# A change to a kernel

A Trainium2 kernel in Tile. Each change is traced through the code before it is run; then its result is given, and at the end why.

## The inputs

From the reference program:

~~~python
D_MODEL = 1024
BATCH = 1
SEQ = 256
DEPTH = 1
MEM_LEN = 256
DA_HEADS = 4
DA_HEAD_DIM = 64
DA_V_DIM = 2 * DA_HEAD_DIM
DA_QK_WIDTH = DA_HEADS * 2 * DA_HEAD_DIM
DA_WIDTH = DA_HEADS * DA_V_DIM
RW_HEADS = 4
RW_HEAD_DIM = 64
RW_WIDTH = RW_HEADS * RW_HEAD_DIM
RW_DECAY_LORA = 64
RW_AAA_LORA = 64
RW_GATE_LORA = 128
RW_COLS = 3 * RW_WIDTH + RW_DECAY_LORA + RW_AAA_LORA + RW_GATE_LORA
MEM_HEADS = 4
MEM_HEAD_DIM = 64
MEM_WIDTH = MEM_HEADS * MEM_HEAD_DIM
D_MIX = DA_WIDTH + RW_WIDTH + MEM_WIDTH
D_IN = 2 * DA_QK_WIDTH + DA_WIDTH + RW_COLS + MEM_WIDTH
Q_BLOCK = 128
N_GROUPS = 4
EXPERTS_PER_GROUP = 4
N_EXPERTS = N_GROUPS * EXPERTS_PER_GROUP
TOP_K_IN_GROUP = 2
D_EXPERT = 512
RMS_EPS = 1e-6
RW_GN_EPS = 64e-5
MASK_VALUE = -1e30
DEPTH_2 = 2
HEAD_DIM = 64
N_HEADS = D_MODEL // HEAD_DIM
A_HEADS = N_HEADS // 2
A_BRANCHES = ((128, 1), (512, 4), (2048, 16))
B_HEADS = N_HEADS - A_HEADS
B_Q_RANK = D_MODEL // 4
IDX_HEADS = 8
IDX_DIM = 32
TOPK_MAX = 256
def setup_inputs(seed=0):
    out = dict(first_inputs(seed))
    for name, value in second_inputs(seed + 1).items():
        if name != "x":
            out[name + "_2"] = value
    return out
def setup_inputs(seed=0):
    import zlib
    import numpy as np
    out = dict(_drawn_inputs(seed))
    spreads = {}
    factors = {'da_lambda_q2': 2.722,
     'da_lambda_k2': 22.514,
     'rw_w2': 22.561,
     'rw_k_k': 23.313,
     'rw_k_a': 3.92,
     'rw_gn_w': 18.435,
     'rw_gn_b': 29.231,
     'mem_norm': 7.357,
     'mem_q_norm': 7.652,
     'mem_k_norm': 8.0,
     'b_group_router': 15.965,
     'b_expert_router': 30.75,
     'final_g_2': 23.823,
     'hyb_cq_g_2': 49.007,
     'swa_sinks_2': 11.321,
     'da_q_norm': 8.0,
     'da_k_norm': 5.717,
     'da_lambda_q1': 46.376,
     'da_lambda_k1': 64.0,
     'da_subln': 6.274,
     'ffn_norm': 6.031,
     'norm_g_2': 2.695,
     'rel_bias_table_2': 3.867}
    for name, (base, spread) in spreads.items():
        noise = np.random.default_rng([zlib.crc32(name.encode()), seed]).standard_normal(out[name].shape)
        drawn = base * np.exp(spread * noise) if base else spread * noise
        out[name] = jnp.asarray(drawn.astype(out[name].dtype))
    for name, factor in factors.items():
        out[name] = (out[name] * factor).astype(out[name].dtype)
    return out
~~~

## The kernel

This version passes the check below. Parts that the changes do not touch are left out, as marked.

~~~python
import itertools
import math
from contextlib import ExitStack, contextmanager
import numpy as np
import concourse.bacc as _bacc
import concourse.bass as bass
import concourse.tile as _tile
from concourse import mybir
from concourse.bass_utils import run_bass_kernel_spmd as _run
F32 = mybir.dt.float32
F32R = mybir.dt.float32r
BF16 = mybir.dt.bfloat16
I32 = mybir.dt.int32
# ... lines 14 to 19 left out
T = 256
# ... lines 21 to 23 left out
class Net:
    def __init__(self, ctx, tc, I):
        self.ctx, self.tc, self.nc, self.I = ctx, tc, tc.nc, I
        nc = self.nc
        self.const = ctx.enter_context(tc.tile_pool(name="const", bufs=1))
        self.wk = ctx.enter_context(tc.tile_pool(name="wk", bufs=2))
        self.dram = ctx.enter_context(tc.tile_pool(name="dram", bufs=1, space=DRAM))
        self.raw0 = ctx.enter_context(tc.tile_pool(name="raw0", bufs=RAW))
# ... lines 32 to 38 left out
    def banks(self, **count):
        self.nbank = count
        with self.tc.tile_pool(name=self.nm("pp"), bufs=1, space=PSUM) as self.pp:
# ... lines 42 to 50 left out
    def setup(self):
        nc = self.nc
        self.ident = self.const.tile([128, 128], F32, name="ident")
# ... lines 54 to 56 left out
        self.mhalf = self.const.tile([128, 1], F32, name="mhalf")
        nc.gpsimd.memset(self.mhalf, -0.5)
        self.cols = self.const.tile([128, NCOL], F32, name="cols")
        nc.scalar.dma_start(self.cols, self.I["cols"])
# ... lines 61 to 66 left out
        r = next(self.ring).tile([128, 4096], F32, name=self.nm("raw"), tag="raw")
# ... lines 68 to 72 left out
        hi = self.wsp.tile([128, 1024], F32R, name=self.nm("wh"), tag="wh")
# ... lines 74 to 87 left out
    def prep(self, h, gain):
        nc = self.nc
        xh = self.wk.tile([128, 8, T], F32R, name=self.nm("xh"), tag="xh", bufs=1)
        xl = self.wk.tile([128, 8, T], F32R, name=self.nm("xl"), tag="xl", bufs=1)
        rs = []
        for t in range(2):
            for a in range(2):
# ... lines 95 to 102 left out
                dh = xh[:, a * 4:a * 4 + 4, t * 128:(t + 1) * 128]
                nc.scalar.copy(dh, xf)
                nc.vector.tensor_sub(xl[:, a * 4:a * 4 + 4, t * 128:(t + 1) * 128], xf, dh.bitcast(F32))
# ... lines 106 to 109 left out
        return xh, xl, rs
    def proj2(self, w, ncol, xh, xl, first):
# ... lines 112 to 115 left out
        def one(t, k):
# ... lines 117 to 119 left out
            self.mm3(out[t][:, :ncol], (xh[:, k, ts], xl[:, k, ts]), (hi[:, s], lo[:, s]), k == 0, k == 7)
# ... lines 121 to 134 left out
                pools += [st.enter_context(self.tc.tile_pool(name=self.nm("raw"), bufs=extra))] * extra
# ... lines 136 to 140 left out
    def phase(self):
        with self.tc.tile_pool(name=self.nm("ph"), bufs=2) as p:
            self.ph = p
# ... lines 144 to 146 left out
    def ffn(self, h, idx):
        nc = self.nc
        xh, xl, rs = self.prep(h, f"ffn_g{idx}")
        hh = self.ph.tile([128, 22, T], F32R, name=self.nm("hh"), tag="hh", bufs=1)
        hl = self.ph.tile([128, 22, T], F32R, name=self.nm("hl"), tag="hl", bufs=1)
        wsrc = self.I[f"ffn{idx}"]
        for j in range(6):
            n = 512 if j < 5 else 256
            if j < 5:
                wg = self.load(wsrc[2 * j])
                g = self.proj2(wg, 512, xh, xl, j == 0)
                wu = self.load(wsrc[2 * j + 1])
                u = self.proj2(wu, 512, xh, xl, j == 0)
            else:
                wgu = self.load(wsrc[10])
                g = self.proj2(wgu[:, :2048], 256, xh, xl, False)
                u = self.proj2(wgu[:, 2048:], 256, xh, xl, False)
            for t in range(2):
                s = self.ph.tile([128, 512], F32, name=self.nm("s"), tag="s")
                nc.scalar.activation(s[:, :n], g[t][:, :n], AF.Silu, scale=rs[t])
                m = self.ph.tile([128, 512], F32, name=self.nm("m"), tag="m")
# ... lines 168 to 173 left out
                nc.scalar.copy(dh, p3)
                nc.vector.tensor_sub(hl[:, 4 * j:4 * j + n // 128, t * 128:(t + 1) * 128], p3, dh.bitcast(F32))
        y = [[self.acc(), self.acc()] for _ in range(2)]
        hn = h
        for b in range(6):
            nk = 4 if b < 5 else 2
            wd = self.load(wsrc[11 + b][:, :nk * 1024])
            parts = [self.split(wd[:, i * 1024:(i + 1) * 1024]) for i in range(nk)]
            def one(t, i, a):
                k = 4 * b + i
                ts = slice(t * 128, (t + 1) * 128)
                s = slice(a * 512, (a + 1) * 512)
                self.mm3(y[t][a], (hh[:, k, ts], hl[:, k, ts]), (parts[i][0][:, s], parts[i][1][:, s]), k == 0, k == 21)
            if b < 5:
                for i in range(nk):
                    for t in range(2):
                        for a in range(2):
                            one(t, i, a)
            else:
                for t in range(2):
                    for a in range(2):
                        for i in range(nk):
                            one(t, i, a)
                        s = slice(a * 512, (a + 1) * 512)
# ... lines 198 to 211 stand in the diff
        src = bass.AP(v.tensor, v.offset + h0 * BL, [[1, 128], [BL, 4], [1, T]])
        self.nc.scalar.dma_start(b, src)
        return b
    def row_bc(self, cols):
        nc = self.nc
        ps = self.trp()
        for t in range(2):
            nc.tensor.transpose(ps[:, t * 128:(t + 1) * 128], cols[t].to_broadcast([128, 128]), self.ident)
        bc = self.wk.tile([128, T], F32, name=self.nm("bc"), tag="bc", bufs=2)
        nc.scalar.copy(bc, ps[:, :T])
        return bc
    def by_k(self, w, n, nk=8):
        kk = 1024 // n
        ps = [self.split(w[:, k * n:min(k + kk, nk) * n]) for k in range(0, nk, kk)]
        def get(k, c0, c1):
            hi, lo = ps[k // kk]
            s = slice((k % kk) * n + c0, (k % kk) * n + c1)
            return hi[:, s], lo[:, s]
        return get
    def by_col(self, w, c, nk=8):
        hi, lo = self.split(w[:, c * nk * 128:(c + 1) * nk * 128])
        def get(k, c0, c1):
            return hi[:, k * 128 + c0:k * 128 + c1], lo[:, k * 128 + c0:k * 128 + c1]
        return get
    def projT(self, get, xh, xl, nk=8, c0=0):
        ps = self.acc()
        for k in range(nk):
            self.mm3(ps[:, :T], get(k, c0, c0 + 128), (xh[:, k, :], xl[:, k, :]), k == 0, k == nk - 1)
        return ps
    def projN(self, get, c0, n, xh, xl):
        out = [self.acc(), self.acc()]
        for k in range(8):
            for t in range(2):
                ts = slice(t * 128, (t + 1) * 128)
                self.mm3(out[t][:, :n], (xh[:, k, ts], xl[:, k, ts]), get(k, c0, c0 + n), k == 0, k == 7)
        return out
    def attn_scores(self, qT, kT, biases, sink=None, raw=False):
        nc, wk = self.nc, self.ph
        out, dens = [], []
        for e in range(2):
            r = slice(64 * e, 64 * e + 64)
            ps = self.acc()
            nc.tensor.matmul(ps[:, 0:128], qT[r, 0:128], kT[r, 0:128], start=True, stop=True)
            nc.tensor.matmul(ps[:, 128:384], qT[r, 128:256], kT[r, :], start=True, stop=True)
# ... lines 256 to 274 left out
    def attn_out(self, s2, v, vcol, oh, ol, j):
        nc, wk = self.nc, self.ph
# ... lines 277 to 287 left out
        nc.scalar.copy(oh[:, j, :], po[:, :T])
        nc.vector.tensor_sub(ol[:, j, :], po[:, :T], oh[:, j, :].bitcast(F32))
# ... lines 290 to 296 left out
    def out_proj(self, wsrc, oh, ol, h):
# ... lines 298 to 300 left out
        for b in range(2):
            wd = self.load(wsrc[b])
            parts = [self.split(wd[:, i * 1024:(i + 1) * 1024]) for i in range(4)]
            def one(t, i, a):
# ... lines 305 to 307 left out
                self.mm3(y[t][a], (oh[:, k, ts], ol[:, k, ts]), (parts[i][0][:, s], parts[i][1][:, s]), k == 0, k == 7)
# ... lines 309 to 321 left out
    def o_tiles(self):
        return [self.ph.tile([128, 8, T], F32R, name=self.nm("o" + c), tag="o" + c, bufs=1) for c in "hl"]
    def evac_rows(self, ps, bc, scale, tag, bufs):
        x = self.ph.tile([128, T], F32, name=self.nm(tag), tag=tag, bufs=bufs)
        self.nc.vector.scalar_tensor_tensor(x, ps[:, :T], scale, bc, OP.mult, OP.mult)
# ... lines 327 to 329 left out
    def swa(self, h):
        nc = self.nc
        W = self.I["swa"]
        xh, xl, rs = self.prep(h, "swa_g")
        bc = self.row_bc(rs)
        w0 = self.load(W[0])
        kT = [self.evac_rows(self.projT(self.by_col(w0, i), xh, xl), bc, 1.0, "kT", 2) for i in range(2)]
        v = self.natural(self.projN(self.by_col(w0, 2), 0, 128, xh, xl), 128, rs, "vs")
        oh, ol = self.o_tiles()
        raws, bias = {}, {}
        def first(j):
# ... lines 341 to 343 left out
            if c == 0:
                raws[g] = self.load(W[1 + g])
            qT = self.evac_rows(self.projT(self.by_col(raws[g], c), xh, xl), bc, 0.125, "qT", 2)
            return self.attn_scores(qT, kT[g], [self.head_bias(bias[0], 2 * (j % 2) + e) for e in range(2)],
                                    self.col("sinks", 2 * j, 2))
        self.staggered(8, first, lambda j, s2: self.attn_out(s2, v, [64 * (j // 4)] * 2, oh, ol, j))
        return self.out_proj(W[3:5], oh, ol, h)
    def natural(self, ps, n, rs, tag):
        out = []
        for t in range(2):
            x = self.sb([n], tag) if tag in ("dq", "dk", "dv", "mq", "mkv") else self.ph.tile(
# ... lines 355 to 358 left out
    def hyb(self, h):
        nc, wk = self.nc, self.ph
        W = self.I["hyb"]
# ... lines 362 to 365 left out
        xh, xl, rs = self.prep(h, "hyb_g")
        bc = self.row_bc(rs)
        w0 = self.load(self.I["hyb_c"])
        cw = self.natural(self.projN(self.by_k(w0, 264), 0, 264, xh, xl), 264, rs, "cw")
        kiT = self.evac_rows(self.projT(self.by_col(w0[:, 8 * 264:], 0), xh, xl), bc, 1.0, "kiT", 1)
        wq = self.load(self.I["hyb_q"])
# ... lines 372 to 430 left out
        oh, ol = self.o_tiles()
        va = self.natural(self.projN(self.by_k(self.load(W[0]), 512), 0, 512, xh, xl), 512, rs, "va")
        raws, bias = {}, {}
        def first_a(j):
            if j % 2 == 0:
                raws[0] = self.load(W[1 + j // 2])
                bias[0] = self.load_bias(2 * j)
            c = 2 * (j % 2)
            qT = self.evac_rows(self.projT(self.by_col(raws[0], c), xh, xl), bc, 0.125, "qa", 2)
            kT = self.evac_rows(self.projT(self.by_col(raws[0], c + 1), xh, xl), bc, 1.0, "ka", 2)
            return self.attn_scores(qT, kT, [self.head_bias(bias[0], c + e) for e in range(2)])
        self.staggered(4, first_a, lambda j, s2: self.attn_out(s2, va, [128 * j, 128 * j + 64], oh, ol, j))
        vb = self.natural(self.projN(self.by_k(self.load(W[3]), 512), 0, 512, xh, xl), 512, rs, "va")
        def first_b(j):
            if j == 0:
                raws[0] = self.load(W[4])
            if j % 2 == 0:
                bias[0] = self.load_bias(8 + 2 * j)
            kT = self.evac_rows(self.projT(self.by_col(raws[0], j), xh, xl), bc, 1.0, "ka", 2)
            bb = []
            for e in range(2):
                t = wk.tile([128, 384], F32, name=self.nm("bb"), tag="bb", bufs=3)
                for (b, sl, _), hb in zip(blocks, self.head_bias(bias[0], 2 * (j % 2) + e)):
                    nc.gpsimd.tensor_tensor(t[:, sl], hb, madd[:, sl], OP.add)
                bb.append((t[:, :128], t[:, 128:]))
            return self.attn_scores(qb[j], kT, bb)
        self.staggered(4, first_b, lambda j, s2: self.attn_out(s2, vb, [128 * j, 128 * j + 64], oh, ol, 4 + j))
        return self.out_proj(W[5:7], oh, ol, h)
    def mixers(self, x):
        nc, wk = self.nc, self.ph
# ... lines 461 to 472 stand in the diff
        v = nat(2, "dv")
        qm = self.natural(self.projN(self.by_k(self.load(self.I["win_m"]), 256), 0, 256, xh, xl), 256, rs, "mq")
        m = next(self.ring).tile([128, 4096], F32, name=self.nm("mem"), tag="raw")
        mem = [m[:, :D], m[:, D:2 * D]]
        for t in range(2):
            nc.sync.dma_start(mem[t], self.I["mem"][t * 128:(t + 1) * 128])
        mh, ml, ms = self.prep(mem, "mem_g")
# ... lines 480 to 486 stand in the diff
            for t in range(2):
                nc.tensor.transpose(ps[:, j * 256 + t * 128:j * 256 + t * 128 + 128],
                                    Y[:, 4 * t + 2 * j:4 * t + 2 * j + 2, :], self.ident)
        p3 = ps.rearrange("p (j t) -> p j t", j=2)
        nc.scalar.copy(oh[:, 4:6, :], p3)
        nc.vector.tensor_sub(ol[:, 4:6, :], p3, oh[:, 4:6, :].bitcast(F32))
        return self.out_proj(self.I["wout"], oh, ol, x)
    def k1(self, name, i=0, n=None):
        o, w = COLS1[name]
        return self.c1[:, o + i:o + i + (w if n is None else n)]
    def sb(self, shape, tag, bufs=1, cls="a"):
        n = int(np.prod(shape))
        for size, count in CLASSES[cls]:
            if n <= size:
                t = self.ph.tile([128, size], F32, name=self.nm(tag), tag=f"{cls}{size}", bufs=count)[:, :n]
                if len(shape) == 2:
                    return t.rearrange("p (a b) -> p a b", a=shape[0])
                if len(shape) == 3:
                    return t.rearrange("p (a b c) -> p a b c", a=shape[0], b=shape[1])
                return t
    def rwkv_inputs(self, W, xh, xl, bc):
        nc = self.nc
        out = [self.sb([2, T], "mix", cls="r") for _ in range(4)]
        for i in range(8):
            if i % 4 == 0:
                raw = self.load(W[i // 4])
            ps = self.projT(self.by_col(raw, i % 4), xh, xl)
            cur = self.sb([T + 1], "cur", cls="r")
            nc.gpsimd.memset(cur[:, 0:1], 0.0)
            nc.vector.tensor_tensor(cur[:, 1:], ps[:, :T], bc, OP.mult)
            d = self.sb([T], "shd", cls="r")
            nc.vector.tensor_sub(d, cur[:, :T], cur[:, 1:])
            nc.vector.scalar_tensor_tensor(out[i // 2][:, i % 2, :], d, self.k1("mu", i, 1), cur[:, 1:],
                                           OP.mult, OP.add)
        return out
    def rwkv(self, rw):
        nc = self.nc
        sb = lambda shape, tag, bufs=1: self.sb(shape, tag, cls="r")
        mm, tr = nc.tensor.matmul, nc.tensor.transpose
        r, k, v = rw[0], rw[1], rw[2]
        xwa, xg = rw[3][:, 0, :], rw[3][:, 1, :]
        wa2, g2 = self.k1("wa2"), self.k1("g2")
# ... lines 529 to 532 left out
        nc.vector.tensor_scalar(half[:, 0:6], self.k1("wa0k"), 0.5, None, OP.mult)
# ... lines 534 to 536 left out
        for t in range(2):
            mm(gps[:, t * 256:t * 256 + 256], xg[:, t * 128:t * 128 + 128], g2, start=True, stop=True)
# ... lines 539 to 542 left out
        for hp in range(2):
            nc.vector.tensor_scalar(kk[:, hp, :], k[:, hp, :], self.k1("kk_g", hp, 1), None, OP.mult)
            nc.scalar.activation(sq[:, hp, :], kk[:, hp, :], AF.Square)
            for t in range(2):
                mm(ssp[:, t * 4 + hp * 2:t * 4 + hp * 2 + 2], sq[:, hp, t * 128:t * 128 + 128], self.k1("bsel"),
# ... lines 548 to 557 left out
        for hp in range(2):
            zp, ap = self.rkb(), self.rkb()
            mm(zp[:, :T], wa2[0:64, hp * 128:hp * 128 + 128], xwa[0:64], start=True, stop=True)
            mm(ap[:, :T], wa2[64:128, hp * 128:hp * 128 + 128], xwa[64:128], start=True, stop=True)
# ... lines 562 to 564 left out
            S, A, K = sg[:, hp, :], a[:, hp, :], kk[:, hp, :]
# ... lines 566 to 572 left out
            nc.vector.tensor_tensor_scan(wx.rearrange("p c t -> p (c t)"), dec.rearrange("p c t -> p (c t)"),
                                         self.k1("reset"), 0.0, OP.mult, OP.add)
# ... lines 575 to 577 left out
            nc.scalar.activation(A, ap[:, :T], AF.Tanh, bias=half[:, 2 + hp:3 + hp], scale=0.5)
            nc.vector.tensor_tensor(K, ip[:, :T], K, OP.mult)
            nc.vector.tensor_scalar(S, A, -1.0, half[:, 4 + hp:5 + hp], OP.add, OP.mult)
            nc.vector.tensor_scalar(A, A, -0.5, -0.5, OP.mult, OP.add)
# ... lines 582 to 584 left out
            nc.vector.tensor_tensor(A, A, K, OP.mult)
            nc.vector.tensor_tensor(c4(nb[:, hp, :]), c4(A), IW, OP.mult)
            nc.vector.tensor_tensor(c4(kt[:, hp, :]), c4(kn[:, hp, :]), IW, OP.mult)
            nc.vector.scalar_tensor_tensor(bo[:, hp, :], r[:, hp, :], self.k1("rk_g", hp, 1), kn[:, hp, :],
                                           OP.mult, OP.mult)
        tiles = lambda z: [z[:, 0, :], z[:, 1, :]]
# ... lines 591 to 593 left out
        for t in range(2):
            for hp in range(2):
                mm(bp[:, t * 4 + hp * 2:t * 4 + hp * 2 + 2], bon[hp][:, t * 128:t * 128 + 128], self.k1("bsel"),
# ... lines 597 to 599 left out
        maskkr = self.k1("maskkr").unsqueeze(1).to_broadcast([128, 4, 128])
# ... lines 601 to 613 left out
        m64 = lambda name, n=8: self.k1(name).unsqueeze(1).to_broadcast([128, n, 64])
# ... lines 615 to 632 left out
        def chunk_mm(ps, lhsT, rhs, n=64, more=None, half=None):
# ... lines 634 to 642 left out
        ps = self.rkb()
# ... lines 644 to 646 left out
        N0T, X, XT = sb([8, 64], "N0T"), sb([8, 64], "X"), sb([8, 64], "XT")
# ... lines 648 to 686 left out
        for par in range(2):
# ... lines 688 to 701 left out
            nc.vector.tensor_tensor(MT[:, par::2], pm.rearrange("p (t h) c -> p t h c", t=2),
                                    self.k1("eye").unsqueeze(1).unsqueeze(1).to_broadcast([128, 2, 2, 64]), OP.add)
# ... lines 704 to 708 left out
        ps = self.rkb()
        p3 = chunk_mm(ps, CR[:, :, 64:], Vn, more=(NR[:, :, 64:], Uv))
        Y = sb([8, 64], "Y")
        nc.scalar.copy(Y, p3)
        S = [None, DW[:, 0]]
# ... lines 714 to 724 left out
        for e in range(2):
# ... lines 726 to 732 left out
            yv = Y.rearrange("p (i e) c -> p i e c", e=2)
# ... lines 734 to 736 left out
        nc.vector.tensor_reduce(mean, Y, AX.X, OP.add)
        nc.vector.tensor_scalar(mean, mean, 1.0 / 64, None, OP.mult)
        b64 = lambda z: z.unsqueeze(2).to_broadcast([128, 8, 64])
        nc.vector.tensor_tensor(Y, Y, b64(mean), OP.subtract)
        sq = sb([8, 64], "Ysq")
        nc.scalar.activation(sq, Y, AF.Square, scale=0.125)
# ... lines 743 to 745 left out
        nc.vector.tensor_tensor(Y, Y, b64(var), OP.mult)
        row = lambda name: self.k1(name).rearrange("p (h c) -> p h c", h=4).unsqueeze(1).to_broadcast([128, 2, 4, 64])
        y4 = Y.rearrange("p (t h) c -> p t h c", t=2)
        nc.vector.tensor_tensor(y4, y4, row("gn_w"), OP.mult)
        nc.gpsimd.tensor_tensor(Vn, Vn, b64(bonus), OP.mult)
        nc.vector.tensor_tensor(y4, y4, row("gn_b"), OP.add)
        nc.vector.tensor_tensor(Y, Y, Vn, OP.add)
        nc.vector.tensor_tensor(Y, Y, g.rearrange("p t (h c) -> p (t h) c", h=4), OP.mult)
        return Y
    def head_norm(self, x, nh, out, eps=1e-6):
        nc = self.nc
        sq = self.sb([512], "hsq", 1)
        n = nh * 64
        nc.scalar.activation(sq[:, :n], x, AF.Square, scale=0.125)
        ss = self.sb([8], "hss", 2)
        v = lambda z: z.rearrange("p (h c) -> p h c", c=64)
        nc.vector.tensor_reduce(ss[:, :nh], v(sq[:, :n]), AX.X, OP.add)
        self.rstd(ss[:, :nh], eps, out=ss[:, :nh])
        nc.vector.tensor_tensor(v(out), v(x), ss[:, :nh].unsqueeze(2).to_broadcast([128, nh, 64]), OP.mult)
    def heads_T(self, xs, nj, gain, scale, tag):
        nc = self.nc
        out = self.sb([nj, T], tag, 1)
        for t in range(2):
            self.head_norm(xs[t], 2 * nj, xs[t])
            ps = self.trp()
            for j in range(nj):
                nc.tensor.transpose(ps[:, j * 128:j * 128 + 128], xs[t][:, j * 128:j * 128 + 128], self.ident)
            nc.vector.tensor_scalar(out[:, :, t * 128:t * 128 + 128],
# ... lines 774 to 781 stand in the diff
            nc.gpsimd.affine_select(dist[:, sl], dist[:, sl], pattern=[[-1, n]], compare_op=OP.is_ge, fill=1.0e33,
                                    base=128 * b, channel_multiplier=1)
# ... lines 784 to 795 stand in the diff
            bias = sb([384], "dbias", 2)
            nc.vector.tensor_scalar(bias, dist, -(2.0 ** (-8.0 * (h + 1) / 4)), None, OP.mult)
            bb = (bias[:, 0:128], bias[:, 128:])
            s, den = self.attn_scores(qT[:, h], kT[:, h], [bb, bb], raw=True)
            nc.vector.tensor_scalar(den[1], den[1], nlam, None, OP.mult)
            for b, sl in parts:
                nc.vector.tensor_scalar(s[1][:, sl], s[1][:, sl], den[1][:, b:b + 1], None, OP.mult)
                nc.vector.scalar_tensor_tensor(s[0][:, sl], s[0][:, sl], den[0][:, b:b + 1], s[1][:, sl],
                                               OP.mult, OP.add)
            return s[0]
        def second(h, s):
            pt = self.trp()
            for i in range(3):
                nc.tensor.transpose(pt[:, i * 128:(i + 1) * 128], s[:, i * 128:(i + 1) * 128], self.ident)
            pT = sb([384], "pT", 2)
            nc.scalar.copy(pT, pt[:, :384])
            hs = slice(128 * h, 128 * h + 128)
            if h == 0:
                po[:] = [self.acc(), self.acc()]
            nc.tensor.matmul(po[0][:, hs], pT[:, 0:128], v[0][:, hs], start=True, stop=True)
            nc.tensor.matmul(po[1][:, hs], pT[:, 128:256], v[0][:, hs], start=True, stop=False)
            nc.tensor.matmul(po[1][:, hs], pT[:, 256:384], v[1][:, hs], start=False, stop=True)
        self.staggered(4, first, second)
        for t in range(2):
            o = sb([512], "do", 1)
# ... lines 821 to 832 left out
            nc.vector.tensor_scalar(xf, ps.rearrange("p (h t) -> p h t", h=4), self.k1("subln"),
                                    1.0 - (0.8 - 0.6 * math.exp(0.0)), OP.mult, OP.mult)
            ts = slice(t * 128, t * 128 + 128)
            nc.scalar.copy(oh[:, 0:4, ts], xf)
            nc.vector.tensor_sub(ol[:, 0:4, ts], xf, oh[:, 0:4, ts].bitcast(F32))
    def mem_attn(self, qm, mkv, oh, ol):
        nc, sb = self.nc, self.sb
        qT = self.heads_T(qm, 2, self.k1("memq_g"), 0.125, "mqT")
        kT = self.heads_T([m[:, :256] for m in mkv], 2, self.k1("memk_g"), 1.0, "mkT")
        def first(j):
            out = []
            for e in range(2):
# ... lines 845 to 848 left out
                for t in range(2):
                    sl = slice(t * 256, t * 256 + 256)
                    nc.tensor.matmul(ps[:, sl], qT[r, j, t * 128:t * 128 + 128], kT[r, j, :], start=True, stop=True)
# ... lines 852 to 854 left out
                    nc.scalar.activation(s[:, sl], ps[:, sl], AF.Exp, bias=nm[:, t:t + 1], accum_out=den[:, t:t + 1])
                nc.vector.reciprocal(den, den)
                for t in range(2):
                    sl = slice(t * 256, t * 256 + 256)
                    nc.vector.tensor_scalar(s[:, sl], s[:, sl], den[:, t:t + 1], None, OP.mult)
                out.append(s)
            return out
        def second(j, s2):
            po = self.acc()
            for e in range(2):
                r = slice(64 * e, 64 * e + 64)
                pt = self.trp()
                for kb in range(2):
                    for t in range(2):
                        nc.tensor.transpose(pt[:, kb * 256 + t * 128:kb * 256 + t * 128 + 128],
                                            s2[e][:, t * 256 + kb * 128:t * 256 + kb * 128 + 128], self.ident)
                pT = sb([512], "mpT", 2)
                nc.scalar.copy(pT, pt)
                c = 256 + 128 * j + 64 * e
                for kb in range(2):
                    nc.tensor.matmul(po[r, :T], mkv[kb][:, c:c + 64], pT[:, kb * 256:kb * 256 + 256],
                                     start=kb == 0, stop=kb == 1)
            nc.scalar.copy(oh[:, 6 + j, :], po[:, :T])
            nc.vector.tensor_sub(ol[:, 6 + j, :], po[:, :T], oh[:, 6 + j, :].bitcast(F32))
        self.staggered(2, first, second)
# ... lines 880 to 887 stand in the diff
                  for n in ("rh", "rl"))
        rw = ck("router").rearrange("p (k n) -> p k n", k=8)
        nc.scalar.copy(rh, rw)
        nc.gpsimd.tensor_tensor(rl, rw, rh.bitcast(F32), OP.subtract)
        xh, xl, rs = self.prep(h, "moe_g")
        L = st([2, 20], "L")
        ps = self.trp()
        for k in range(8):
            self.mm3(ps[:20, :T], (rh[:, k, :], rl[:, k, :]), (xh[:, k, :], xl[:, k, :]), k == 0, k == 7)
        lt = wk.tile([128, 512], F32, name="lt", tag="es", bufs=1)[:, :T]
        nc.scalar.copy(lt[:20], ps[:20, :T])
        ps = self.trp()
        for t in range(2):
            tr(ps[:, t * 32:t * 32 + 20], lt[:20, t * 128:(t + 1) * 128], self.ident[:20, :20])
            nc.vector.scalar_tensor_tensor(L[:, t, :], ps[:, t * 32:t * 32 + 20], rs[t], ck("rbias"), OP.mult, OP.add)
        nh = [wk.tile([128, D], F32R, name=self.nm("nh"), tag="nh", bufs=2) for _ in range(2)]
        nl = [wk.tile([128, D], F32R, name=self.nm("nl"), tag="nl", bufs=2) for _ in range(2)]
        self.moe_rows = (nh, nl)
        for t in range(2):
            for a in range(2):
                s = slice(a * 512, a * 512 + 512)
                xn = wk.tile([128, 512], F32, name=self.nm("xn"), tag="yf", bufs=2)
                nc.scalar.activation(xn, h[t][:, s], AF.Copy, scale=rs[t])
                nc.scalar.copy(nh[t][:, s], xn)
                nc.gpsimd.tensor_tensor(nl[t][:, s], xn, nh[t][:, s].bitcast(F32), OP.subtract)
        tt, red = nc.vector.tensor_tensor, nc.vector.tensor_reduce
        bc = lambda z, *s: z.to_broadcast([128] + list(s))
        key = ck("key4").unsqueeze(1)
        def first_max(x, tag):
            m, eq, km = st([2, 1], tag + "m"), st([2, 4], tag + "e"), st([2, 1], tag + "k")
            red(m, x, AX.X, OP.max)
            tt(eq, x, bc(m, 2, 4), OP.is_equal)
            tt(eq, eq, bc(key, 2, 4), OP.mult)
            red(km, eq, AX.X, OP.max)
            o = st([2, 4], tag + "o")
            tt(o, bc(key, 2, 4), bc(km, 2, 4), OP.is_equal)
# ... lines 924 to 927 left out
        tt(ge, gl, bc(gm, 2, 4), OP.subtract)
# ... lines 929 to 932 left out
        tt(el4, L[:, :, 4:20].rearrange("p t (g e) -> p t g e", g=4), bc(og.unsqueeze(3), 2, 4, 4), OP.mult)
# ... lines 934 to 941 left out
        ogb = bc(og.unsqueeze(3), 2, 4, 4)
        tt(Mk, bc(gm4.unsqueeze(2), 2, 4, 4), ogb, OP.mult)
        M2, G2 = Mk.rearrange("p t g e -> p t (g e)"), G.rearrange("p t g e -> p t (g e)")
        ps = self.trp()
# ... lines 946 to 948 left out
        pos = st([2, 16], "pos")
        p3 = ps[:, 0:32].rearrange("p (t e) -> p t e", t=2)
        nc.vector.scalar_tensor_tensor(pos, p3, 1.0, M2, OP.add, OP.mult)
        nc.vector.tensor_scalar(pos, pos, -1.0, None, OP.add)
        iota = ck("iota").unsqueeze(1)
        def places(q):
            P = wk.tile([128, 2, 256], F32R, name=self.nm("P"), tag="P", bufs=2)
            for t in range(2):
                tt(P[:, t, :].rearrange("p (e s) -> p e s", e=4), bc(pos[:, t, 4 * q:4 * q + 4].unsqueeze(2), 4, 64),
                   bc(iota, 4, 64), OP.is_equal)
            return P
        def gather(q, P):
            xe = self.wk.tile([128, 8, 256], F32, name=self.nm("xe"), tag="xh" if q % 2 == 0 else "xl", bufs=1)
            for k in range(0, 8, 2):
# ... lines 963 to 972 left out
                else:
                    nc.vector.tensor_tensor(xe[:, k:k + 2, :], ps.rearrange("p (k s) -> p k s", k=2),
                                            bc(self.col("moe_g", k, 2).unsqueeze(2), 2, 256), OP.mult)
# ... lines 976 to 986 left out
        tt(gw, o1, bc(w1, 2, 4), OP.mult)
        tt(o2, o2, bc(ex, 2, 4), OP.mult)
        tt(gw, gw, o2, OP.add)
        tt(G, bc(gw.unsqueeze(2), 2, 4, 4), ogb, OP.mult)
        over = wk.tile([128, 2, 16], F32, name="over", tag="over", bufs=1)
        nc.vector.scalar_tensor_tensor(over, pos, float(SLOTS), G2, OP.is_ge, OP.mult)
        big = st([2], "big")
        nc.vector.tensor_reduce(big[:, 0:1], pos.rearrange("p t e -> p (t e)"), AX.X, OP.max)
        tb = self.trp()
        tr(tb[:1, :128], big[:, 0:1], self.ident)
        flag = wk.tile([1, 2], I32, name="flag", tag="flag", bufs=1)
# ... lines 998 to 1001 left out
        W = self.I["moe"]
        y = [[self.acc(), self.acc()] for _ in range(2)]
        def first(p):
# ... lines 1005 to 1009 left out
            for b in range(4):
                w = self.load(W[6 * p + b])
# ... lines 1012 to 1043 left out
        def second(p, kept):
            hT, PT, gate = kept
            po = [self.trp(), self.trp()]
            for b in range(2):
                w = self.load(W[6 * p + 4 + b])
# ... lines 1049 to 1075 left out
    def moe_overflow(self, h):
# ... lines 1077 to 1080 left out
        with tc.If(n >= SLOTS):
            with tc.tile_pool(name="over", bufs=1) as p:
# ... lines 1083 to 1095 left out
                with tc.For_i(0, 8) as pair:
                    for e in range(2):
                        w = []
                        for b in range(6):
                            wj = p.tile([128, 2048], F32, name=f"ow{e}{b}", tag=f"ow{b}")
                            src = self.I["moe"][bass.ds(pair * 6 + b, 1)].rearrange("a p n -> (a p) n")
# ... lines 1102 to 1105 left out
                        for t in range(2):
# ... lines 1107 to 1114 left out
                            hd = p.tile([128, 512], F32, name=f"oh{e}{t}", tag="oh")
# ... lines 1116 to 1131 left out
                                                               OP.mult, OP.add)
    def final(self, h, out):
        nc, wk = self.nc, self.ph
        fg = wk.tile([128, D], F32, name="fg", bufs=1)
        nc.scalar.dma_start(fg, self.I["final_g"])
        for t in range(2):
            sq = wk.tile([128, D], F32, name=self.nm("fsq"), tag="fsq")
            ss = self.wk.tile([128, 1], F32, name=self.nm("ss"), tag="ss", bufs=4)
            nc.scalar.activation(sq, h[t], AF.Square, scale=1.0 / 32, accum_out=ss)
            r = self.rstd(ss, 1e-6)
            nc.vector.scalar_tensor_tensor(sq, h[t], r, fg, OP.mult, OP.mult)
            nc.sync.dma_start(out[t * 128:(t + 1) * 128], sq)
    def run(self, out):
        nc = self.nc
        h = self.new_h()
        for t in range(2):
            nc.sync.dma_start(h[t], self.I["x"][t * 128:(t + 1) * 128])
        with self.banks(acc=4, tr=2, rk=2), self.weights(0, 3), self.phase():
            h = self.mixers(h)
        with self.banks(acc=6, tr=2), self.phase():
            with self.weights(5, 0):
                h = self.moe(h)
            ahead = [self.load(self.I["ffn0"][i]) for i in range(RAW)]
            self.moe_overflow(h)
# ... lines 1156 to 1162 stand in the diff
            for i in (1, 2):
                with self.phase():
                    h = self.ffn(h, i)
            with self.phase():
                h = self.swa(h)
            with self.phase():
                h = self.ffn(h, 3)
            with self.phase():
                self.final(h, out)
SLOTS = 64
COLSM = {}
NCM = 0
for _n, _w in (("router", 160), ("rbias", 20), ("key4", 4), ("iota", 64), ("tri", 128), ("ones", 128)):
    COLSM[_n] = (NCM, _w)
    NCM += _w
COLS = {}
NCOL = 0
CLASSES = {"r": ((8, 8), (128, 2), (260, 4), (512, 14), (1024, 5)),
           "a": ((8, 12), (128, 1), (260, 2), (384, 3), (512, 9), (1024, 2))}
BL = 384
def _add(name, n):
    global NCOL
    COLS[name] = (NCOL, n)
    NCOL += n
for _i in range(4):
    _add(f"ffn_g{_i}", 8)
_add("hyb_g", 8)
_add("cq_g", 2)
for _n in ("attn_g", "mem_g", "moe_g"):
    _add(_n, 8)
_add("swa_g", 8)
_add("sinks", 16)
# ... lines 1195 to 1201 stand in the diff
    NC1 += _w
def _blk(w, c0, n):
    k = w.shape[0] // 128
    return w[:, c0:c0 + n].reshape(k, 128, n).transpose(1, 0, 2).reshape(128, k * n)
def _cols(*ws):
    return np.concatenate([_blk(w, c, 128) for w in ws for c in range(0, w.shape[1], 128)], 1)
def pack_ffn(w1, w3, w2):
    out = []
    for j in range(5):
        out.append(_blk(w1, 512 * j, 512))
        out.append(_blk(w3, 512 * j, 512))
    out.append(np.concatenate([_blk(w1, 2560, 256), _blk(w3, 2560, 256)], 1))
    for b in range(5):
        out.append(_blk(w2[512 * b:512 * b + 512], 0, 1024))
    last = _blk(w2[2560:], 0, 1024)
    out.append(np.concatenate([last, np.zeros_like(last)], 1))
    return np.ascontiguousarray(np.stack(out))
def bias_const():
    d = np.arange(BL) - 127
    df = np.maximum(d, 1).astype(np.float32)
    big = 16 + (np.log(df / np.float32(16)) / np.float32(math.log(128.0)) * np.float32(16)).astype(np.int32)
    bucket = np.where(d < 16, np.maximum(d, 0), np.minimum(big, 31))
    onehot = (bucket[None, :] == np.arange(32)[:, None]).astype(np.float32)
    c = (d <= 128).astype(np.int32) + (d % 4 == 0) + (d % 16 == 0)
    ok = d >= 0
    rows = np.empty((32, BL), np.float32)
    rows[:8] = np.where(ok & (c > 0), np.log(np.maximum(c, 1).astype(np.float32)), -1e30)
    rows[8:16] = np.where(ok, 0.0, -1e30)
    rows[16:] = np.where(ok & (d <= 127), 0.0, -1e30)
    return onehot, rows
def colvec(v):
    return np.asarray(v).reshape(-1, 128).T
def cols1(X):
    c = np.zeros((128, NC1), np.float32)
    def put(name, arr):
        o, n = COLS1[name]
        arr = np.asarray(arr)
        if arr.ndim == 1:
            arr = np.tile(arr[None], (128, 1))
        assert arr.shape == (128, n), (name, arr.shape)
        c[:, o:o + n] = arr
    f = lambda k: X[k][0]
    put("mu", colvec(f("rw_mu")))
    put("wa0k", np.concatenate([colvec(f("rw_w0")), colvec(f("rw_a0")), colvec(f("rw_k_a"))], 1))
    put("kk_g", colvec(f("rw_k_k")))
    put("rk_g", colvec(f("rw_r_k")))
    put("daq_g", colvec(f("da_q_norm")))
    put("dak_g", colvec(f("da_k_norm")))
    put("subln", colvec(f("da_subln")))
    put("memq_g", np.tile(f("mem_q_norm"), 2)[:, None])
# ... lines 1252 to 1258 stand in the diff
    m = np.arange(64)[None]
    q = p % 64
    one = lambda z: z.astype(np.float32)
    put("bsel", one(p // 64 == np.arange(2)[None]))
    put("maskkr", one(np.concatenate([q < m, q <= m], 1)))
    put("bd8", one(q // 8 == m // 8))
    put("low8", one((q // 8 == m // 8) & (m < q)))
    put("eye", one(q == m))
    for b in (16, 32, 64):
        put(f"off{b}", one((q // b == m // b) & (2 * q // b != 2 * m // b)))
    put("reset", one(np.arange(260) % 65 == 0))
    return c
def pack(X):
    X = {k: np.asarray(v) for k, v in X.items()}
    A = {}
    c = np.zeros((128, NCOL), np.float32)
    def put(name, arr):
        o, n = COLS[name]
        assert arr.shape[1] == n, (name, arr.shape)
        c[:arr.shape[0], o:o + n] = arr
    for i in range(4):
        l, s = divmod(i, 2)
        A[f"ffn{i}"] = pack_ffn(X["ffn_w1_2"][l, s], X["ffn_w3_2"][l, s], X["ffn_w2_2"][l, s])
        put(f"ffn_g{i}", colvec(X["norm_g_2"][l, 2 * s]))
    tab = X["rel_bias_table_2"]
    A["bconst"] = np.concatenate([*bias_const(), tab, tab], 1).astype(np.float32)
    w = X["swa_w_in_2"][0]
    k0, k1, vv = w[:, 1024:1088], w[:, 1088:1152], w[:, 1152:]
    b0 = np.concatenate([k0, k0, k1, k1, vv, np.zeros_like(vv)], 1)
    wo = X["swa_w_out_2"][0]
    A["swa"] = np.stack([_cols(b0), _cols(w[:, :512]), _cols(w[:, 512:1024]),
                         _blk(wo[:512], 0, 1024), _blk(wo[512:], 0, 1024)])
    put("swa_g", colvec(X["norm_g_2"][1, 1]))
    put("sinks", np.tile(X["swa_sinks_2"][0][None], (128, 1)))
    w = X["hyb_w_in_2"][0]
    qa, ka, va, cq, kb, vb, ki, wi = np.split(w, np.cumsum([512, 512, 512, 256, 512, 512, 32]), axis=1)
    wo = X["hyb_w_out_2"][0]
    A["hyb"] = np.stack([_blk(va, 0, 512),
                         *[_cols(qa[:, c:c + 128], ka[:, c:c + 128], qa[:, c + 128:c + 256], ka[:, c + 128:c + 256])
                           for c in (0, 256)],
                         _blk(vb, 0, 512), _cols(kb), _blk(wo[:512], 0, 1024), _blk(wo[512:], 0, 1024)])
    A["hyb_c"] = np.concatenate([_blk(np.concatenate([cq, wi], 1), 0, 264), _cols(np.concatenate([ki] * 4, 1))], 1)
    A["hyb_q"] = _blk(np.concatenate([X["hyb_wq_b_2"][0], X["hyb_wq_idx_2"][0]], 1), 0, 768)
    put("hyb_g", colvec(X["norm_g_2"][0, 1]))
    put("cq_g", colvec(X["hyb_cq_g_2"][0]))
    put("attn_g", colvec(X["attn_norm"][0]))
    put("mem_g", colvec(X["mem_norm"][0]))
    put("moe_g", colvec(X["ffn_norm"][0]))
    A["cols1"] = cols1(X)
    w = X["w_in"][0]
    A["win"] = np.stack([_cols(w[:, 1536:2048]), _cols(w[:, 2048:2560])] + [_blk(w, c, 512) for c in (0, 512, 1024)])
    A["win_m"] = _blk(w, 2560, 256)
    A["memkv"] = _blk(X["w_mem_kv"][0], 0, 512)
# ... lines 1312 to 1317 stand in the diff
    rb = np.concatenate([X["b_group_router"][0], X["b_expert_router"][0]])
    p = np.arange(128)
    for name, arr in (("router", _blk(rw, 0, 20)), ("rbias", np.tile(rb[None], (128, 1))),
                      ("key4", np.tile(np.float32([[4, 3, 2, 1]]), (128, 1))),
                      ("iota", np.tile(np.arange(64, dtype=np.float32)[None], (128, 1))),
                      ("tri", (p[:, None] < p[None]).astype(np.float32)), ("ones", np.ones((128, 128), np.float32))):
        o, n = COLSM[name]
        m[:, o:o + n] = arr
    A["colsm"] = m
    blocks = []
    for p in range(8):
        gu = [np.concatenate([X["w_e_gate"][0, e], X["w_e_up"][0, e]], 1) for e in (2 * p, 2 * p + 1)]
        dn = [X["w_e_down"][0, e] for e in (2 * p, 2 * p + 1)]
        for ws in (gu, dn):
            blocks += [np.concatenate([_blk(w[c:c + 256], 0, 1024) for w in ws], 1)
                       for c in range(0, ws[0].shape[0], 256)]
    A["moe"] = np.stack(blocks)
    A["final_g"] = np.tile(X["final_g_2"][None], (128, 1))
    A["x"] = X["x"][0]
    A["mem"] = X["mem"][0]
    A["cols"] = c
    return A
def kernel(**inputs):
    arrays = {k: np.ascontiguousarray(v) for k, v in pack(inputs).items()}
    nc = _bacc.Bacc("TRN2", target_bir_lowering=False, num_devices=1)
    I = {k: nc.dram_tensor(f"in_{k}", list(v.shape), mybir.dt.from_np(v.dtype), kind="ExternalInput").ap()
         for k, v in arrays.items()}
    out = nc.dram_tensor("out", [T, D], F32, kind="ExternalOutput").ap()
    with _tile.TileContext(nc, schedule_with_timeline_sim=True) as tc, ExitStack() as ctx:
        Net(ctx, tc, I).run(out)
    r = _run(nc, [{f"in_{k}": v for k, v in arrays.items()}], core_ids=[0])
    return r.results[0]["out"].reshape(1, T, D)
~~~

## The check

Each version is built for the chip and then run in the instruction-level simulator with its race detector on. The run must end, and the outputs must be finite and agree with the reference within bounds. A version can fail by a data race, a semaphore race, a deadlock, NaN or inf, wrong values, a read of memory that it has not written, or a refusal by the build. The simulator fills memory that was never written with NaN and refuses most reads of bytes that still belong to an earlier tile. Tile gives a tile its slot at its first write; tiles of one tag take their slots in the order in which the code first writes them, while other ready work may be reordered; a deadlock over slots is found when the kernel is built. The race detector takes semaphore waits and drains, with what follows from them, as order. Queue order serves between TensorE's matmuls and transposes, except in the row-tile case below; on another engine it does not order a compute instruction's write after an earlier compute instruction's read, whatever the distance. It also counts as data races, when nothing orders them, two engines on one PSUM bank and 32-partition quadrant, reads included; two matmuls from different row tiles of one tiling mode into one bank and quadrant; and two Pool instructions in which different Q7 cores both read or both write the same 16 partitions, the cores being counted from each operand's start partition. A wait on an engine's compute instruction covers its earlier compute instructions. Most reads of SBUF or PSUM bytes last written under another tensor's name are refused, padding included.

## Change 1, to the kernel above

~~~diff
--- before.py
+++ after.py
@@ -198,14 +198,15 @@
                         nc.vector.scalar_tensor_tensor(hn[t][:, s], y[t][a], 0.5, h[t][:, s], OP.mult, OP.add)
         return hn
     def bias_vectors(self):
-        nc, wk = self.nc, self.ph
-        oh = wk.tile([32, 3 * BL], F32, name="bias_const", bufs=1)
-        nc.scalar.dma_start(oh[:, :2 * BL + 32], self.I["bconst"])
+        nc = self.nc
+        oh = self.sb([1024], "bias_const")[:32, :2 * BL + 32]
+        nc.scalar.dma_start(oh, self.I["bconst"])
         ps = self.trp()
-        nc.tensor.matmul(ps[:32, :BL], oh[:, 2 * BL:2 * BL + 32], oh[:, :BL], start=True, stop=True)
-        nc.vector.tensor_add(oh[:, 2 * BL:], ps[:32, :BL], oh[:, BL:2 * BL])
+        nc.tensor.matmul(ps[:32, :BL], oh[:, 2 * BL:], oh[:, :BL], start=True, stop=True)
+        rows = oh[:, BL:2 * BL]
+        nc.vector.tensor_add(rows, ps[:32, :BL], rows)
         self.bvec = self.dram.tile([32, BL], F32, name="bvec")
-        nc.scalar.dma_start(self.bvec, oh[:, 2 * BL:])
+        nc.scalar.dma_start(self.bvec, rows)
     def load_bias(self, h0):
         b = self.ph.tile([128, 4, T], F32, name=self.nm("bias"), tag="bias", bufs=2)
         v = self.bvec
@@ -461,12 +462,15 @@
         c1 = wk.tile([128, NC1], F32, name="c1", tag="c1", bufs=1)
         nc.scalar.dma_start(c1, self.I["cols1"])
         self.c1 = c1
-        pos = wk.tile([128, 2 + T], I32, name="pos", tag="pos", bufs=1)
-        nc.scalar.dma_start(pos, self.I["pos"])
+        self.cm = self.const.tile([128, NCM], F32, name="cm")
         xh, xl, rs = self.prep(x, "attn_g")
         bc = self.row_bc(rs)
         W = self.I["win"]
-        Y = self.rwkv(self.rwkv_inputs(W, xh, xl, bc))
+        nc.scalar.dma_start(self.cm, self.I["colsm"])
+        rw = self.rwkv_inputs(W, xh, xl, bc)
+        self.bias_vectors()
+        dist, nlam = self.diff_consts()
+        Y = self.rwkv(rw)
         nat = lambda i, tag: self.natural(self.projN(self.by_k(self.load(W[2 + i]), 512), 0, 512, xh, xl), 512, rs, tag)
         qT = self.heads_T(nat(0, "dq"), 4, self.k1("daq_g"), 0.125, "dqT")
         kT = self.heads_T(nat(1, "dk"), 4, self.k1("dak_g"), 1.0, "dkT")
@@ -480,7 +484,7 @@
         mkv = self.natural(self.projN(self.by_k(self.load(self.I["memkv"]), 512), 0, 512, mh, ml), 512, ms, "mkv")
         oh = self.wk.tile([128, 8, T], F32R, name=self.nm("oh"), tag="xh", bufs=1)
         ol = self.wk.tile([128, 8, T], F32R, name=self.nm("ol"), tag="xl", bufs=1)
-        self.diff_attn(qT, kT, v, pos, oh, ol)
+        self.diff_attn(qT, kT, v, dist, nlam, oh, ol)
         self.mem_attn(qm, mkv, oh, ol)
         ps = self.trp()
         for j in range(2):
@@ -774,8 +778,12 @@
                                     ps[:, :nj * 128].rearrange("p (j t) -> p j t", j=nj), gain, scale,
                                     OP.mult, OP.mult)
         return out
-    def diff_attn(self, qT, kT, v, pos, oh, ol):
+    def diff_consts(self):
         nc, sb = self.nc, self.sb
+        pos = sb([2 + T], "pos").bitcast(I32)
+        nc.scalar.dma_start(pos, self.I["pos"])
+        lam = sb([256], "lam")
+        nc.scalar.dma_start(lam, self.I["lam"])
         dist = sb([384], "dist")
         for b, sl, n in ((0, slice(0, 128), 128), (1, slice(128, 384), 256)):
             nc.vector.tensor_tensor(dist[:, sl], pos[:, b:b + 1].to_broadcast([128, n]), pos[:, 2:2 + n], OP.subtract)
@@ -784,12 +792,15 @@
         ls = sb([2], "ls")
         lj = sb([64], "lj")
         for i in range(2):
-            nc.vector.tensor_tensor_reduce(lj, self.k1("lam", 128 * i, 64), self.k1("lam", 128 * i + 64, 64), 1.0, 0.0,
+            nc.vector.tensor_tensor_reduce(lj, lam[:, 128 * i:128 * i + 64], lam[:, 128 * i + 64:128 * i + 128], 1.0, 0.0,
                                            OP.mult, OP.add, ls[:, i:i + 1])
         nc.scalar.activation(ls, ls, AF.Exp)
         nlam = sb([1], "nlam")
         nc.vector.tensor_tensor(nlam, ls[:, 1:2], ls[:, 0:1], OP.subtract)
         nc.vector.tensor_scalar(nlam, nlam, -(0.8 - 0.6 * math.exp(0.0)), None, OP.add)
+        return dist, nlam
+    def diff_attn(self, qT, kT, v, dist, nlam, oh, ol):
+        nc, sb = self.nc, self.sb
         parts = ((0, slice(0, 128)), (1, slice(128, 384)))
         po = [None, None]
         def first(h):
@@ -880,8 +891,7 @@
     def moe(self, h):
         nc, wk = self.nc, self.ph
         mm, tr = nc.tensor.matmul, nc.tensor.transpose
-        cm = wk.tile([128, NCM], F32, name="cm", tag="cm", bufs=1)
-        nc.scalar.dma_start(cm, self.I["colsm"])
+        cm = self.cm
         ck = lambda n: cm[:, COLSM[n][0]:COLSM[n][0] + COLSM[n][1]]
         st = lambda shape, tag: wk.tile([128] + shape, F32, name=self.nm(tag), tag=tag, bufs=1)
         rh, rl = (wk.tile([128, 512], F32R, name=n, tag="yr", bufs=4)[:, :160].rearrange("p (k n) -> p k n", k=8)
@@ -1156,7 +1166,6 @@
         self.ahead = ahead
         with self.banks(acc=6, tr=2), self.weights(1, 5):
             with self.phase():
-                self.bias_vectors()
                 h = self.ffn(h, 0)
             with self.phase():
                 h = self.hyb(h)
@@ -1195,7 +1204,7 @@
 COLS1 = {}
 NC1 = 0
 for _n, _w in (("mu", 8), ("wa0k", 6), ("kk_g", 2), ("rk_g", 2), ("daq_g", 1), ("dak_g", 1), ("subln", 1),
-               ("memq_g", 1), ("memk_g", 1), ("bsel", 2), ("wa2", 256), ("g2", 256), ("lam", 256), ("gn_w", 256),
+               ("memq_g", 1), ("memk_g", 1), ("bsel", 2), ("wa2", 256), ("g2", 256), ("gn_w", 256),
                ("gn_b", 256), ("maskkr", 128), ("low8", 64), ("bd8", 64), ("eye", 64), ("off16", 64), ("off32", 64),
                ("off64", 64), ("reset", 260)):
     COLS1[_n] = (NC1, _w)
@@ -1252,7 +1261,6 @@
     put("memk_g", np.tile(f("mem_k_norm"), 2)[:, None])
     put("wa2", np.concatenate([f("rw_w2"), f("rw_a2")], 0))
     put("g2", f("rw_g2"))
-    put("lam", np.concatenate([f("da_lambda_q1"), f("da_lambda_k1"), f("da_lambda_q2"), f("da_lambda_k2")]))
     put("gn_w", f("rw_gn_w"))
     put("gn_b", f("rw_gn_b"))
     p = np.arange(128)[:, None]
@@ -1312,6 +1320,8 @@
     wo = X["w_out"][0]
     A["wout"] = np.stack([_blk(wo[:512], 0, 1024), _blk(wo[512:], 0, 1024)])
     ps = X["positions"][0]
+    lam = np.concatenate([X[f"da_lambda_{n}"][0] for n in ("q1", "k1", "q2", "k2")])
+    A["lam"] = np.tile(lam[None], (128, 1))
     A["pos"] = np.concatenate([ps.reshape(2, 128).T, np.tile(ps[None], (128, 1))], 1).astype(np.int32)
     m = np.zeros((128, NCM), np.float32)
     rw = np.concatenate([X["w_group_router"][0], X["w_expert_router"][0]], 1)
~~~

### Trace

**Step 1. Inventory of hunks.**
- `bias_vectors`: its tile moves from a private `bias_const` of 3*BL = 1152 floats to class tag `a1024`. The sum goes in place over columns 384:768. It uses one `trp` bank and the DRAM tile `bvec`.
- `mixers`: the private `pos` tile goes; `self.cm` appears in pool `const`, loaded on the scalar queue; `bias_vectors()` and `diff_consts()` run between `rwkv_inputs` and `rwkv`.
- The `diff_attn` call and signature take `dist, nlam`.
- `diff_consts`: `pos` and `lam` in `a260`, `dist` in `a384`, `ls` and `nlam` in `a8`, `lj` in `a128`.
- `moe`: `cm` becomes `self.cm`.
- `run`: `bias_vectors()` leaves the ffn 0 phase.
- `COLS1`, `cols1`, `pack`: `lam` moves out of `cols1` into its own array.

**Step 2. Indices in `bias_vectors`.** `oh = self.sb([1024], "bias_const")[:32, :2 * BL + 32]` is [32, 800]. `bconst` concatenates onehot (384), rows (384) and `tab, tab` (16 + 16), so 800 columns on 32 rows, an exact fill. The stationary operand `oh[:, 2 * BL:]` ends at 800 and is [32, 32]; it held only the table before as well, through `2 * BL + 32`. The moving operand is columns 0:384. The output `ps[:32, :BL]` takes 1536 bytes of one 2 KiB bank. Nothing unwritten is read, since the columns 800:1024 and partitions 32:128 are never touched.

**Step 3. Does the in-place add destroy something still needed?** `nc.vector.tensor_add(rows, ps[:32, :BL], rows)` writes 384:768. The matmul reads 0:384 and 768:800, so it does not meet those bytes. The add reads and writes each element at one address, and it has one PSUM input only, which respects the PSUM page of the Trainium skill. The outgoing DMA reads `rows` after the add through a tracked dependency. The result is the same sum as before.

**Step 4. Slots of `a1024`, count 2.** First writers in code order: `bias_const`, then `dqT` ([4, 256] = 1024), then `dkT`. `dkT` may have to await a slot. The last reader of `bias_const` is the DMA to `bvec`, which depends on the add, the matmul and the load, none of which depends on `dkT`. The slot therefore comes free; no cycle.

**Step 5. Slots of `a260`, count 2.** `pos` (258) and `lam` (256) take both. Next of that size is `qm`: `natural(..., 256, rs, "mq")` goes through `sb([n])`, two tiles of 256. `pos` ends with the two subtractions into `dist`, `lam` with the two `tensor_tensor_reduce`. Both ends precede `qm` in the code and need nothing of it. The tag also existed already because of `qm`, so its 2 slots add no space.

**Step 6. Long holders: `dist` in `a384` (3) and `nlam` in `a8` (12).** Both now live from before `rwkv` until `diff_attn`'s `first(3)`. Between them the printed class "a" tiles are `hsq`, `hss`, the natural outputs and the transposed heads: sizes 512, 8, 256, 1024. None needs 384 in that span. Inside `diff_attn`, `dbias` and `pT` use the remaining two slots. Would a strict rotation be trapped by `dist`? It would have been in the earlier code too, where `dist` came first, followed by eight more `a384` tiles; slots are taken from those free, as the language's scheduler description has it. For `a8`, one extra held slot of twelve (`nlam`; `ls` dies at once) against `hss` tiles that each end within `head_norm`. The `rwkv` tiles use class "r", which is separate. `rstd` is left out; its extra tiles, if any, would be short-lived.

**Step 7. Types.** `sb([2 + T], "pos").bitcast(I32)` keeps 258 elements of 4 bytes; `I["pos"]` is int32 [128, 258], so the DMA does not cast, which the DMA page would forbid on the scalar queue. The subtraction reads int32 and writes F32, as before. Reads go through the same tile that the DMA wrote, not another name.

**Step 8. `lam`.** `A["lam"]` is [128, 256], rows q1, k1, q2, k2 of 64. Trip i = 0 multiplies 0:64 by 64:128; i = 1 takes 128:192 by 192:256. These are the former columns. `lj` is rewritten at i = 1; the output is scratch, in order on one engine with tracked waits. `put("lam")` and the `COLS1` entry vanish together, so `put` never meets an absent name. The `lam` and `ps` variables in `pack` shadow nothing used afterwards in the printed lines.

**Step 9. Does `self.cm` hold its data when `moe` reads it?** It sits in `const`, open for the whole kernel, so leaving the mixers phase does not release it. The load is the only writer and `ck(...)` reads views of that same tile. NCM = 160 + 20 + 4 + 64 + 128 + 128 = 504, the shape of `m`.

**Step 10. Is `bvec` safe across the long gap?** It is written in mixers and read by `load_bias` in `hyb` and `swa`, with `tc.If` and `For_i` of `moe_overflow` in between. The pool `dram` stays open. The load goes through `bass.AP(v.tensor, ...)`, the same tracked tensor. Completion is also demanded before `bias_const`'s slot can be rewritten by a later `a1024` tile or phase. Values agree, as `I["bconst"]` is constant.

**Step 11. PSUM.** Mixers run under `banks(acc=4, tr=2, rk=2)`, so `trp()` exists. The K = 32 matmul gets one of two banks, perhaps the one whose earlier occupant (`row_bc`, read by a scalar copy) must be released first, and the next occupant waits for the vector add. No two engines meet on that bank, and no other row tile writes there meanwhile.

**Step 12. Neighbours.** The two `affine_select` on Pool follow the `cur` memsets and touch disjoint columns of `dist`, starting at partition 0, so each Q7 core stays with its own partitions. The scalar DMAs for `bconst`, `pos`, `lam` and `cm` depend on nothing that follows them.

**Step 13. Space.** Mixers: −1032 (`pos`) −1024 (`c1`) +2016 (`cm`), about −40 bytes. `moe`: unchanged. ffn 0: +2016 −4608. `hyb`, `swa`, later ffn and `final`: +2016 bytes each. Totals cannot be formed because the `hyb` tiles and `RAW` are left out. The ffn 0 phase, with `hh` and `hl` at 22528 bytes each, carried 4608 bytes more than its sisters, so those keep room; `hyb` remains the one unproved place.

**Step 14. Weighing.** No fault was met. The riskiest new access is the late read of `bvec`, closed by `self.bvec = self.dram.tile(...)` in a pool open throughout, and second `dkT` on `bias_const`'s slot, closed by the DMA as last reader. The residual doubt is 2016 bytes in `hyb`. The forecast is a pass.

Verdict before the run: it passes the check (chance of passing: 83 in 100).

### Result

The version passed the check.

## Why change 1 passed

A near version deadlocked:

~~~text
DeadlockException: Deadlock detected!
Tile pos_263_1590 (needed by I-1591, InstDMACopy from kernel.py::783) is waiting for a slot of tag 'a260' of pool 'ph_5' (bufs=2); all of that tag's slots are held by mq_229_1459, mq_230_1461.
Tile raw_460_2342 (needed by I-2343, InstDMACopy from kernel.py::68) is waiting for a slot of tag 'raw' of pool 'raw0' (bufs=3); all of that tag's slots are held by raw_370_1948, raw_379_2014, raw_459_2332.
Tile wh_377_1962 (needed by I-1964, InstTensorCopy from kernel.py::75) is waiting for a slot of tag 'wh' of pool 'wsp_4' (bufs=3); all of that tag's slots are held by wh_371_1950, wh_373_1954, wh_375_1958.
[cut]
~~~

From that version to this one:

~~~diff
--- before.py
+++ after.py
@@ -470,4 +470,5 @@
         rw = self.rwkv_inputs(W, xh, xl, bc)
         self.bias_vectors()
+        dist, nlam = self.diff_consts()
         Y = self.rwkv(rw)
         nat = lambda i, tag: self.natural(self.projN(self.by_k(self.load(W[2 + i]), 512), 0, 512, xh, xl), 512, rs, tag)
@@ -484,5 +485,5 @@
         oh = self.wk.tile([128, 8, T], F32R, name=self.nm("oh"), tag="xh", bufs=1)
         ol = self.wk.tile([128, 8, T], F32R, name=self.nm("ol"), tag="xl", bufs=1)
-        self.diff_attn(qT, kT, v, oh, ol)
+        self.diff_attn(qT, kT, v, dist, nlam, oh, ol)
         self.mem_attn(qm, mkv, oh, ol)
         ps = self.trp()
@@ -778,5 +779,5 @@
                                     OP.mult, OP.mult)
         return out
-    def diff_attn(self, qT, kT, v, oh, ol):
+    def diff_consts(self):
         nc, sb = self.nc, self.sb
         pos = sb([2 + T], "pos").bitcast(I32)
@@ -798,4 +799,7 @@
         nc.vector.tensor_tensor(nlam, ls[:, 1:2], ls[:, 0:1], OP.subtract)
         nc.vector.tensor_scalar(nlam, nlam, -(0.8 - 0.6 * math.exp(0.0)), None, OP.add)
+        return dist, nlam
+    def diff_attn(self, qT, kT, v, dist, nlam, oh, ol):
+        nc, sb = self.nc, self.sb
         parts = ((0, slice(0, 128)), (1, slice(128, 384)))
         po = [None, None]
~~~

The riskiest place is tag `a260`, which `CLASSES` gives two slots in class "a". `sb([2 + T], "pos")` needs 258 columns and `sb([256], "lam")` needs 256, so both fall into it, together with the two `mq` tiles of `qm`.

The line that keeps it right is `dist, nlam = self.diff_consts()`, placed before `Y = self.rwkv(rw)` and so before `qm`. `pos` and `lam` take the two slots first. Their last readers are the subtractions into `dist` and the two `tensor_tensor_reduce`, none of which needs `qm`, so `mq` gets its slots afterwards.

The near version allocated `pos` inside `diff_attn`, after `qm`. Its message shows `pos_263_1590` waiting while `mq_229_1459` and `mq_230_1461` hold `a260`. `mq` is next read in `mem_attn`, by `heads_T(qm, ...)`. There `hss` (tag `a8`) stands behind `ls`, which needs `lam`, and `hsq` (tag `a512`) stands behind `do`, which needs `dist`. Tiles of one tag are first written in code order, so the cycle likely closes there; the message does not print that link. The `raw` and `wh` waits are likely downstream.

Before the change, `pos` had its own tag with `bufs=1` and `lam` lay in `c1`, so neither competed for `a260`.

On a chip. No chip run of this version is shown, and a pass in the simulator leaves that open.

The trace in hindsight. The forecast was right. Step 5 decided it: it counts two slots, puts `pos` and `lam` first, and finds that their ends "need nothing of it", meaning `qm`. Step 14 then names `bvec` and the `a1024` slot as riskiest, although the near version deadlocked on `a260`.

Step 13 is false in "`hyb` remains the one unproved place": the comparison with ffn 0 covers the later ffn phases only. `swa` also gains 2016 bytes (504 × 4) and its tiles are partly left out.

Step 11's "earlier occupant (`row_bc`, read by a scalar copy)" rested on the left-out bank lines. Step 6 rested partly on the left-out `rstd` and `attn_scores`.

The pass settles the open space doubt in `hyb` and `swa`, and that holding `dist` and `nlam` through `rwkv` causes no slot deadlock.

To carry over. When a private tile moves into a shared size-class tag, list that tag's tiles in first-write order and check that each holder's last reader does not itself wait, directly or through another tag's order, on a later tile of the same tag for which no other slot can come free. Here the same allocations pass before `qm` and deadlock after it.
